# A change to a kernel

A Trainium2 kernel in Tile. Each change is traced through the code before it is run; then its result is given, and at the end why.

## The inputs

From the reference program:

~~~python
D_MODEL = 2048
BATCH = 1
SEQ = 512
DEPTH = 1
HG_HEADS = 8
HG_DK = 128
HG_DV = 128
HG_WIDTH = HG_HEADS * HG_DK
HG_CHUNK = 64
AT_HEADS = 16
AT_KV_HEADS = 4
AT_HEAD_DIM = 64
AT_GROUP = AT_HEADS // AT_KV_HEADS
AT_WIDTH = AT_HEADS * AT_HEAD_DIM
KV_WIDTH = AT_KV_HEADS * AT_HEAD_DIM
WINDOW = 128
BLOCK = 128
N_BUCKETS = 32
MAX_EXACT = N_BUCKETS // 2
MAX_DISTANCE = 128
D_FF = 4 * D_MODEL
N_BRANCH = 2
EPS = 1e-6
NEG_INF = -1e30
IN_WIDTH = 4 * HG_WIDTH + AT_WIDTH + 2 * KV_WIDTH + N_BRANCH * D_MODEL
IN_OFFSETS = (
    HG_WIDTH,
    2 * HG_WIDTH,
    3 * HG_WIDTH,
    4 * HG_WIDTH,
    4 * HG_WIDTH + AT_WIDTH,
    4 * HG_WIDTH + AT_WIDTH + KV_WIDTH,
    4 * HG_WIDTH + AT_WIDTH + 2 * KV_WIDTH,
    4 * HG_WIDTH + AT_WIDTH + 2 * KV_WIDTH + D_MODEL,
)
kernel_name = "hgrn2_swa_sink_gated_hybrid_block"
_first_inputs = setup_inputs
_narrow_inputs = setup_inputs
~~~

The reference program's inputs, by name, type and shape:

~~~text
x: float32 [1, 512, 2048]
c: float32 [1, 2048]
w_ada: float32 [1, 2048, 12288]
b_ada: float32 [1, 12288]
norm1_g: float32 [1, 2048]
norm2_g: float32 [1, 2048]
w_in: float32 [1, 2048, 9728]
hg_lb_logits: float32 [2, 1024]
hg_out_norm_g: float32 [1, 128]
q_norm_g: float32 [1, 64]
k_norm_g: float32 [1, 64]
attn_sinks: float32 [1, 16]
rel_bias_table: float32 [32, 16]
w_branch_hg: float32 [1, 1024, 2048]
w_branch_attn: float32 [1, 1024, 2048]
w_out: float32 [1, 2048, 2048]
w_ff1: float32 [1, 2048, 8192]
w_ff2: float32 [1, 8192, 2048]
~~~

## The kernel

This version passes the check below. Parts that the changes do not touch are left out, as marked.

~~~python
import math
from contextlib import ExitStack
import numpy as np
import concourse.bass as bass
import concourse.tile as tile
from concourse import mybir
from concourse._compat import with_exitstack
F32 = mybir.dt.float32
F32R = mybir.dt.float32r
AF = mybir.ActivationFunctionType
ALU = mybir.AluOpType
AX = mybir.AxisListType
PSUM = bass.MemoryType.PSUM
P = 128
T = 512
D = 2048
KT = 16
NH = 8
EPS = 1e-6
G0 = 12
# ... lines 21 to 33 stand in the diff
WT = 7 * 2 * P
MLP = ("B", "S")
MID = ("O", "L")
class Plan:
    def __init__(self):
        self.clk = {"PE": 0.0, "DVE": 0.0, "ACT": 0.0}
        self.last = 0.0
        self.gens = []
        self.live = {}
    def op(self, eng, ns):
        now = self.clk["PE"]
        t = max(self.clk[eng], now if eng != "PE" else 0.0) + ns
        self.clk[eng] = t
        self.last = max(self.last, t + 200.0)
    def spawn(self, gen, rank=1):
        self.gens.append([rank, len(self.gens), 0.0, gen])
        self.gens.sort(key=lambda e: (e[0], e[1]))
    def drive(self, lag=2500.0):
        progress = True
        while progress:
            progress = False
            for e in list(self.gens):
                now = self.clk["PE"]
                if e[2] > now or max(self.clk["DVE"], self.clk["ACT"]) > now + (lag if e[0] < 9 else 1000.0):
                    continue
                self.last = now
                try:
                    r = next(e[3])
                    e[2] = now + 1.0 if r == "wait" else 0.0 if r == "go" else self.last + 600.0
                except StopIteration:
                    self.gens.remove(e)
                    r = None
                progress = progress or r != "wait"
                if r != "wait":
                    break
    def until(self, cond):
        n = 0
        while not cond():
            self.drive()
            if not cond():
                self.clk["PE"] += 200.0
# ... lines 75 to 82 stand in the diff
    fst = ctx.enter_context(tc.tile_pool(name="fst", bufs=1))
    act = ctx.enter_context(tc.tile_pool(name="act", bufs=1))
    cst = ctx.enter_context(tc.tile_pool(name="cst", bufs=1))
    tiny = ctx.enter_context(tc.tile_pool(name="tiny", bufs=1))
    psA = ctx.enter_context(tc.tile_pool(name="psA", bufs=NACC, space=PSUM))
    psM = ctx.enter_context(tc.tile_pool(name="psM", bufs=NMX, space=PSUM))
    dram = ctx.enter_context(tc.tile_pool(name="dram", bufs=1, space=bass.MemoryType.DRAM))
    cst.tile([P, FILL], F32, name="fill")
    late = ctx.enter_context(ExitStack())
    pools = {"mid": late.enter_context(tc.tile_pool(name="mid", bufs=1))}
    def home(tag):
        return pools["mlp"] if tag in MLP else pools["mid"] if tag in MID else act
    uid = [0]
    def nm(s):
        uid[0] += 1
        return f"{s}_{uid[0]}"
    def free_size(ap):
        n = 1
        for s in ap.shape[1:]:
            n *= s
        return n
    def tt(out, in0, in1, op):
        nc.vector.tensor_tensor(out=out, in0=in0, in1=in1, op=op)
        pl.op("DVE", free_size(out) * 1.04 + 70)
    def stt(out, in0, scalar, in1, op0, op1):
        nc.vector.scalar_tensor_tensor(out=out, in0=in0, scalar=scalar, in1=in1, op0=op0, op1=op1)
        pl.op("DVE", free_size(out) * 1.04 + 70)
# ... lines 110 to 119 left out
    SETS = {AF.Exp: 6, AF.Ln: 6, AF.Sigmoid: 2}
# ... lines 121 to 126 left out
    def sact(out, in_, func, **kw):
        need = SETS.get(func)
        c = free_size(out) * 0.833 + 100 + (93 if "accum_out" in kw else 0)
        if need is not None:
            act_set(need)
        nc.scalar.activation(out=out, in_=in_, func=func, **kw)
        pl.op("ACT", c)
# ... lines 134 to 139 left out
    def take(tag, shape=None, dt=F32, name=None):
        pl.live[tag] = pl.live.get(tag, 0) + 1
        return home(tag).tile(shape or [P, T], dt, tag=tag, bufs=BUFS[tag], name=nm(name or tag))
    def drop(tag, n=1):
        pl.live[tag] -= n
        assert pl.live[tag] >= 0, tag
    def room(tag, n=1):
        return pl.live.get(tag, 0) + n <= (NMX if tag == "mx" else BUFS[tag])
    def need(tag, n=1):
        while not room(tag, n):
            yield "wait"
    def mx():
        pl.live["mx"] = pl.live.get("mx", 0) + 1
        return psM.tile([P, T], F32, tag="mx", name=nm("mx"))
    def acc():
        return psA.tile([P, T], F32, tag="acc", name=nm("acc"))
    def small(n=4):
        return tiny.tile([P, n], F32, tag="s", bufs=8, name=nm("s"))
    def cload(name, shape, src, dt=F32):
# ... lines 159 to 165 left out
        SP.dma_start(out=t, in_=xT[:, kt, :])
# ... lines 167 to 207 left out
    def split(src, hi, lo):
        sact(hi, src, AF.Copy)
        tt(lo, src, hi.bitcast(F32), ALU.subtract)
    def mm3(ps, whi, wlo, x, first, last):
        mm(ps, whi, x[0], first, False)
        mm(ps, whi, x[1], False, False)
        mm(ps, wlo, x[0], False, last)
# ... lines 215 to 219 left out
        sact(w, ps, AF.Ln, bias=eps, scale=s)
        sact(y, w, AF.Exp, scale=-0.5)
# ... lines 222 to 225 left out
        for _ in gen:
            pass
    items = []
    loads = []
    def add_load(src, n):
        loads.append((src, n))
        return len(loads) - 1
    def add_item(ld, c0, w, emit, pre=None, post=None, prep=None):
        items.append((ld, c0, w, emit, pre, post, prep or split_plain))
    def wt():
        return act.tile([P, WT], F32R, tag="wt", bufs=BUFS["wt"], name=nm("wt"))
    def split_plain(raw):
        t = wt()
        hi, lo = t[:, 0:T], t[:, T:2 * T]
        split(raw, hi, lo)
        return hi, lo
    def add_tile(srcs, xs, post, pre=None):
        cell = {}
        nk = 8 * len(srcs)
        for hf, src in enumerate(srcs):
            ld = add_load(src, 1024)
            for q in range(2):
                k0 = hf * 8 + q * 4
                def emit(hi, lo, k0=k0):
                    x = xs(k0 + 4)
                    if k0 == 0:
                        cell["ps"] = acc()
                    for k in range(4):
                        mm3(cell["ps"], hi[:, k * P:(k + 1) * P], lo[:, k * P:(k + 1) * P], x[k0 + k], k0 + k == 0,
                            k0 + k == nk - 1)
                        if k == 1:
                            pl.drive()
                end = k0 + 4 == nk
                add_item(ld, q * T, T, emit, pre if k0 == 0 else None, (lambda: post(cell["ps"])) if end else None)
    def ready(tiles):
        def get(k):
            pl.until(lambda: len(tiles) >= k)
            return tiles
        return get
    def halves(w, n):
        return [w[n, :, 0:1024], w[n, :, 1024:2048]]
    ahead_of = {}
    doubled = set()
    todo = []
    state = {"load": 0, "split": 0, "item": 0}
    raws = {}
    wts = {}
    def pump_loads():
# ... lines 274 to 280 stand in the diff
                n -= 2 * P
                raw = raw[:, 0:n]
                full, src = src, src[:, 0:n]
# ... lines 284 to 290 stand in the diff
                            in_=full[:, None, 3 * c:4 * c].to_broadcast([P, 2, c]), accum_op=ALU.add)
                raw = (raw, s, tag)
            raws[state["load"]] = raw
            state["load"] += 1
    def pump_splits(upto):
        while state["split"] < min(upto + 1, len(items)):
            ld, c0, w, *_, prep = items[state["split"]]
            wts[state["split"]] = prep(raws[ld][:, c0:c0 + w]) if prep is split_plain else prep(*raws[ld])
            state["split"] += 1
    def step(ahead=AHEAD, drive=True):
        i = state["item"]
        state["item"] += 1
        pump_loads()
        pump_splits(i + ahead_of.get(i, ahead))
        pump_loads()
        _, _, _, emit, pre, post, _ = items[i]
        if pre:
            pre()
        emit(*wts.pop(i))
        if post:
            post()
        if todo:
            todo.pop(0)()
        if drive:
            pl.drive()
    def ada_step(a, raw, kt):
        if kt == 0:
            ts(a, raw, c_act[:, 0:1], ALU.mult)
        else:
            stt(a, raw, c_act[:, kt:kt + 1], a, ALU.mult, ALU.add)
# ... lines 321 to 323 left out
    def ada_acc():
        return pools["mid"].tile([P, T], F32, tag="aa", bufs=1, name=nm("aa"))
    def ada_rest():
        n = 0
        raw = []
        def fetch(n):
            while len(raw) < min(n + BUFS["ada"], 256):
                t = pools["mid"].tile([P, T], F32, tag="ada", bufs=BUFS["ada"], name=nm("ada"))
                SP.dma_start(out=t, in_=wada2[len(raw)])
                raw.append(t)
        fetch(0)
        for g in range(4):
            for q in range(4):
                cb = ada_acc()
                SP.dma_start(out=cb, in_=bass.AP(cd.tensor, cd.offset + T * q, [[0, P], [1, T]]))
                lead = state["item"] + 2
                while state["item"] < lead:
# ... lines 341 to 354 stand in the diff
                tt(t, t, adaq[:, :, q], ALU.add)
            tt(adaT[:, d], t, adaT[:, d], ALU.add)
            yield
    h = []
    ev = {}
    def evac_to(key, tag, func):
        def post(ps):
            pl.until(lambda: room(tag))
            t = take(tag)
            sact(t, ps, func)
            ev[key] = t
        return post
    def evac_silu(key, tag):
        def post(ps):
            pl.until(lambda: room(tag))
            t = take(tag)
            sact(t, ps, AF.Sigmoid)
            tt(t, ps, t, ALU.mult)
            ev[key] = t
        return post
# ... lines 375 to 377 left out
    def start_evac(i, j, ps):
        last = j == KT // 2 - 1
# ... lines 380 to 407 left out
    held = {}
    for j in range(KT // 2):
        for g in range(G0 // 2):
            if g % 2 == 0:
                ld = add_load(wg0[j, g // 2], 1024)
            def emit(hi, lo, j=j, g=g):
                for s in range(2):
                    i = 2 * g + s
                    if i not in HELD:
                        ps = mx()
                    elif j == 0:
                        ps = held[i] = acc() if i in HELD[:NACC] else mx()
                    else:
                        ps = held[i]
                    stop = i not in HELD or j == KT // 2 - 1
                    for k in range(2):
                        c = slice((2 * s + k) * P, (2 * s + k + 1) * P)
                        mm3(ps, hi[:, c], lo[:, c], h[2 * j + k], (i not in HELD or j == 0) and k == 0, stop and k == 1)
                    start_evac(i, j, ps)
            add_item(ld, (g % 2) * T, T, emit)
    n_start = len(items)
    widx = [0]
    def next_win():
        n = widx[0]
        widx[0] += 1
        return halves(win, n)
    hx = ready(h)
    for hd in range(NH):
        if hd == 2:
            for kk in akeys:
                add_tile(next_win(), hx, evac_to((1, kk), "O", AF.Copy))
        for kk in ("f", "q", "v", "g"):
# ... lines 440 to 442 left out
            if kk == "f":
                add_tile(next_win(), hx, evac_to(key, "C", AF.Sigmoid))
            elif kk == "v":
                add_tile(next_win(), hx, evac_to(key, "C", AF.Copy))
            else:
                add_tile(next_win(), hx, evac_silu(key, "C"))
    n_mix = len(items)
    m = {}
# ... lines 451 to 463 stand in the diff
            if br == 0:
                pl.until(lambda: room("C"))
                m[n] = take("C")
                tt(m[n], ps, s, ALU.mult)
            else:
# ... lines 469 to 474 stand in the diff
        return post
    def split_raw(src, dst):
        for t in src:
            yield from need("O", 2)
            hi, lo = take("O", dt=F32R), take("O", dt=F32R)
            split(t, hi, lo)
            drop("O")
            dst.append((hi, lo))
            yield
    def split_hg():
        yield from split_raw(ohg, xb[1])
    def split_m():
        for n in range(KT):
            while n not in msdone:
                yield "wait"
            hi, lo = take("A", dt=F32R), take("A", dt=F32R)
            split(m[n], hi, lo)
            drop("C")
# ... lines 493 to 512 stand in the diff
    def xload(n):
        def pre():
            xr[n] = take("T")
            SP.dma_start(out=xr[n], in_=xT[:, n, :])
        return pre
    def out_post(n):
        def post(ps):
            t = take("C")
            stt(t, ps, adaT[:, 32 + n:33 + n], xr.pop(n), ALU.mult, ALU.add)
            drop("T")
            x1.append(t)
            if n == 0:
                sqs["a"] = take("T")
                sact(sqs["a"], t, AF.Square)
            else:
                sq = take("T")
                sact(sq, t, AF.Square)
                tt(sqs["a"], sqs["a"], sq, ALU.add)
                drop("T")
            if n == KT - 2:
                pl.until(lambda: not pl.gens)
                late.close()
                pools["mlp"] = late.enter_context(tc.tile_pool(name="mlp", bufs=1))
                stt(G2, adaT[:, 64:80], 1.0, g2_sb, ALU.add, ALU.mult)
            if n == 4:
                act_set(6)
# ... lines 539 to 550 stand in the diff
            mm3(ps[:, c], hi[:, k * P:(k + 1) * P], lo[:, k * P:(k + 1) * P], part(mg[4 * q + k], c), q + k == 0,
                q + k == 6)
    def x1_half(c, ps):
        stt(x1[-1][:, c], ps[:, c], adaT[:, 47:48], sqs["x"][:, c], ALU.mult, ALU.add)
        sact(sqs["q"][:, c], x1[-1][:, c], AF.Square)
    def sum_half(c):
# ... lines 557 to 560 left out
    def make_h2(kt, c=slice(0, T)):
        scale_h2(kt, c)
        shift_h2(kt, c)
    def scale_h2(kt, c=slice(0, T)):
        if kt == len(h2):
            h2.append((take("A", dt=F32R), take("A", dt=F32R)))
# ... lines 567 to 570 left out
    def shift_h2(kt, c=slice(0, T)):
        hi, lo = part(h2[kt], c)
# ... lines 573 to 575 left out
        stt(lo, t[:, c], b, hi.bitcast(F32), ALU.add, ALU.subtract)
# ... lines 577 to 582 left out
    def last_emit(q):
        def emit(hi, lo):
            a, b = HALF
            i = state["item"]
            kept.append((hi, lo))
            pl.until(lambda: len(mg) >= 4 * q + 4)
            if q == 0:
                sqs["pa"], sqs["pb"] = acc(), acc()
            out_part(q, a, sqs["pa"])
            if q < 3:
                return
            sqs["q"] = take("T")
            x1_half(a, sqs["pa"])
            drop("A", 32)
            out_part(0, b, sqs["pb"])
            pump_splits(i)
            sum_half(a)
            sqs["r"], sqs["w"] = take("T"), take("T")
            norm_half(a)
            out_part(1, b, sqs["pb"])
            make_h2(0, a)
            pump_splits(i + 1)
            out_part(2, b, sqs["pb"])
            out_part(3, b, sqs["pb"])
            x1_half(b, sqs["pb"])
            drop("T")
            make_h2(1, a)
            kept.clear()
# ... lines 611 to 621 left out
    def first_emit(kt):
        def emit(hi, lo):
# ... lines 624 to 668 left out
    for kt in range(KT):
        if kt % 2 == 0:
            ld = add_load(wfg[kt // 2], 1024)
# ... lines 672 to 676 left out
    tb = {}
# ... lines 678 to 692 left out
        tb[j] = [x, y]
# ... lines 694 to 696 left out
        hi, lo = take("B", dt=F32R), take("B", dt=F32R)
# ... lines 698 to 701 left out
        tb[j] = [x, (z[:, 0, :], z[:, 1, :]), (hi[:, a], lo[:, a]), (hi[:, b], lo[:, b])]
    def t_last(j):
        a, b = HALF
        hi, lo = part(h2[2 * j], b)
        split(tb[j][0][:, a], hi, lo)
        drop("T")
        tb[j][0] = (hi, lo)
    def hidden(r, g):
        hi, lo = take("B", dt=F32R), take("B", dt=F32R)
        split(r, hi, lo)
        drop("T")
        a_t[g].append((hi, lo))
# ... lines 714 to 718 left out
    def ff1_post(g):
        def post(ps):
            hidden(relu2(ps), g)
        return post
    waiting = []
    def split_waiting(g):
        rs = list(waiting)
        waiting.clear()
        if rs:
            todo.append(lambda: [hidden(r, g) for r in rs])
    def ff2_post(g, n):
        def post(ps):
            stt(x1[n], ps, adaT[:, 80 + n:81 + n], x1[n], ALU.mult, ALU.add)
            if g == NG - 1:
                SP.dma_start(out=outT[n], in_=x1[n])
            if n == KT - 1:
# ... lines 735 to 797 stand in the diff
            sact(r0, r0, AF.Square)
            sact(r1[:, a], e2[:, 0, :], AF.Relu, scale=-1.0)
            sact(r1[:, b], e1[:, 1, :], AF.Relu, scale=-1.0)
# ... lines 801 to 816 stand in the diff
            while todo:
                todo.pop(0)()
        for n in range(KT):
            if n % 2 == 0:
                ld = add_load(wff2[g, n // 2], 1024)
            early = g == NG - 1 and n < 4
            def part2(n, ks):
                hi, lo, ps = kept2[n]
                for k in ks:
                    mm3(ps, hi[:, k * P:(k + 1) * P], lo[:, k * P:(k + 1) * P], a_t[g][k], k == 0, k == 3)
            def emit(hi, lo, n=n, early=early, part2=part2):
                kept2[n] = (hi, lo, mx() if n < 3 and not early or early and n == 3 else acc())
                if not early:
                    pl.until(lambda: len(a_t[g]) == GF)
                    part2(n, range(4))
                    return
                part2(n, range(2))
                if n == 0:
                    flush()
                if n == 3:
                    for m in range(4):
                        part2(m, range(2, 4))
            def post(n=n, early=early):
                for m in range(4) if early else (n,):
                    ff2_post(g, m)(kept2.pop(m)[2])
                    if m == 3 and early or m < 3 and not early:
                        drop("mx")
# ... lines 844 to 848 left out
    def tiles45(i):
        def post(ps):
            waiting.append(relu2(ps))
            if i == 1:
                rest = lambda: None
                todo.append(lambda: (t_last(0), t_last(1)))
                for j in range(2, KT // 2):
                    if j == 6:
                        todo.extend([rest] * (16 - len(todo)))
                    if j > 5:
                        todo.append(lambda j=j: (t_sums(j), t_split(j), t_last(j)))
                    else:
                        todo.extend([lambda j=j: (t_sums(j), t_split(j)), lambda j=j: t_last(j), rest])
# ... lines 862 to 893 left out
    def startup():
        nf = [0]
        raw = {}
# ... lines 897 to 903 left out
        ps = mx()
# ... lines 905 to 915 left out
        r1, w = take("T"), take("T")
# ... lines 917 to 922 left out
        cell = {}
# ... lines 924 to 949 left out
        def make_h(j):
# ... lines 951 to 956 left out
            for kt in (c0, c0 + 1):
# ... lines 958 to 963 left out
                else:
                    stt(t, t, s, r1, ALU.mult, ALU.mult)
                    sact(hi, t, AF.Identity, bias=b)
                    stt(lo, t, b, hi.bitcast(F32), ALU.add, ALU.subtract)
                drop("C")
                h.append((hi, lo))
# ... lines 970 to 978 left out
        for j in range(8):
            if j == 6:
                mask_load()
            for g in range(G0 // 2):
                step(2, drive=False)
                if j < 7:
                    for r in SCH[g]:
                        if r < 4:
                            ada_round(j + 1, r)
                        elif r == 4:
                            ada_end(j + 1)
                        else:
# ... lines 991 to 997 stand in the diff
        sq, y = take("L"), take("L")
        sact(sq, raw, AF.Square)
        yield
        p2 = mx()
        mm(p2, bones, sq)
# ... lines 1003 to 1005 left out
        stt(raw, raw, kg_sb, y, ALU.mult, ALU.mult)
        drop("L", 2)
    def q_rstd(tiles, out):
        yield from need("L", 4)
        yield from need("mx")
        p2 = mx()
        sqs4 = []
        for t in tiles:
            sqs4.append(take("L"))
# ... lines 1015 to 1019 left out
        drop("L", 4)
        yield
        yield from need("L")
        sq = take("L")
# ... lines 1024 to 1038 left out
        sact(y, y, AF.Exp, scale=-0.5)
# ... lines 1040 to 1045 left out
    def att_unit(c, n, i, st):
# ... lines 1047 to 1060 left out
        m22, es22 = (t.rearrange("q (a b) -> q a b", b=2) for t in (m4, es))
# ... lines 1062 to 1074 left out
        for j in range(4):
            L = ls[j // 2][:, j % 2, 0:w]
# ... lines 1077 to 1080 left out
        for j in range(4):
            L = ls[j // 2][:, j % 2, 0:w]
# ... lines 1083 to 1113 left out
    def attention(c):
        st = {}
        for kk in akeys:
            while (c, kk) not in ev:
                yield "wait"
# ... lines 1119 to 1128 left out
        def v_nat():
# ... lines 1130 to 1134 left out
            sact(vT.rearrange("p (n c) -> p n c", c=P), pst.rearrange("p (n c) -> p n c", c=P), AF.Copy)
            drop("mx")
        def part(g):
            yield from g
            fin.append(1)
        for g in (k_norm(kn), v_nat(), q_rstd(qn, rq)):
            pl.spawn(part(g), 2)
        while len(fin) < 3:
            yield "wait"
        vn = vT.rearrange("p (n c) -> p n c", c=P)
        yield from need("O", 4)
        o = [take("O") for _ in range(4)]
        oat.extend(o)
        st.update(q=qn, k=kn, vn=vn, rq=rq, bias=bias, o=o)
        st["done"] = 0
        def unit(n, i):
            yield from att_unit(c, n, i, st)
            st["done"] += 1
        for i in range(8):
            while st["done"] < i - 1:
                yield "wait"
            pl.spawn(unit(i // 2, i % 2), 2)
# ... lines 1157 to 1164 stand in the diff
        hgc["m"] = take("L", [P, P], mybir.dt.uint32)
        G.dma_start(out=hgc["m"], in_=mask_d)
    def hg_consts():
        vcopy(mask, hgc["m"])
        drop("L")
        hgc["rmask"] = take("C")
        nc.vector.memset(hgc["rmask"], 1.0)
        nc.vector.memset(hgc["rmask"].rearrange("p (n c) -> p n c", c=64)[:, :, 0:1], 0.0)
        hgc["smz"] = take("C", [P, 4, P])
        nc.vector.memset(hgc["smz"], 0.0)
        hgc["kez"] = take("C", [P, 8, 64])
# ... lines 1176 to 1179 left out
    def hgrn(hd):
        def wait(k):
            while (k, hd) not in ev:
                yield "wait"
        yield from wait("f")
        f = ev["f", hd]
        yield from need("C")
        yield from need("T")
        k, f2 = take("C"), take("T")
# ... lines 1189 to 1194 left out
        sact(f2, f2, AF.Ln, scale=2.0 ** 64)
# ... lines 1196 to 1204 left out
        b3 = chunks(b)
# ... lines 1206 to 1209 left out
        sact(bm, bm, AF.Exp, scale=-1.0)
        sact(bl, bl, AF.Exp, scale=-1.0)
        sact(b, b, AF.Exp)
        yield
        yield from wait("q")
        while hgc["kfree"] < hd:
            yield "wait"
# ... lines 1217 to 1240 left out
        while hgc["sfree"] < hd:
            yield "wait"
# ... lines 1243 to 1250 left out
        yield from wait("v")
# ... lines 1252 to 1306 left out
        sact(y, y, AF.Exp, scale=-0.5)
# ... lines 1308 to 1312 left out
        tt(sq, po, y[:, :, None].to_broadcast([P, 4, P]), ALU.mult)
        drop("mx")
        yield
        yield from need("mx")
# ... lines 1317 to 1320 left out
        yield from wait("g")
        yield from need("O")
        t = take("O")
        stt(t, po, hgg_sb, ev["g", hd], ALU.mult, ALU.mult)
        drop("mx")
        drop("C")
        ohg.append(t)
        if hd == NH - 1:
            drop("C", 3)
    ctx.enter_context(tc.manual_schedule())
    startup()
    assert state["item"] == n_start
    hg_consts()
    pl.spawn(attention(0), 2)
    for hd in range(NH):
# ... lines 1336 to 1345 stand in the diff
    a, b = _AQ + (8 * c + j) * 64, _AQ + (8 * c + 4 + j) * 64
    return list(range(a, a + 64)) + list(range(b, b + 64))
def _bucket(dist):
    n = np.maximum(dist, 0)
    nf = np.maximum(n, 1).astype(np.float32)
    large = 16 + (np.log(nf / np.float32(16)) / np.float32(math.log(8.0)) * np.float32(16)).astype(np.int32)
    return np.where(n < 16, n, np.minimum(large, 31))
def kernel(**inputs):
    import concourse.bacc as _bacc
    import concourse.tile as _tile
    from concourse.bass_utils import run_bass_kernel_spmd as _run
    I = {k: np.asarray(v) for k, v in inputs.items()}
    cc = np.ascontiguousarray
# ... lines 1359 to 1364 stand in the diff
    a1 = cc(w_ada[:, 0:4096].reshape(KT, P, 2, 8, 256).transpose(3, 0, 1, 2, 4).reshape(8, KT, P, 512))
    a2 = cc(w_ada[:, 4096:].reshape(KT, 4, 32, 4, 16, P).transpose(3, 1, 4, 5, 2, 0).reshape(256, P, T))
    w_in = I["w_in"][0]
    r = lambda a, n=P: list(range(a, a + n))
    att = [[r(_AK + 128 * c), r(_AV + 128 * c)] + [_aq_cols(c, j) for j in range(4)] for c in range(2)]
    tiles = list(att[0])
    for hd in range(NH):
        if hd == 2:
            tiles += att[1]
        tiles += [r(o + 128 * hd) for o in (_HF, _HQ, _HI, _HG)]
# ... lines 1375 to 1381 stand in the diff
            rows += [q - _AQ for q in _aq_cols(c, j)]
    wbat = kxn(I["w_branch_attn"][0][rows])
    wbhg = kxn(I["w_branch_hg"][0])
# ... lines 1385 to 1393 stand in the diff
    dist = u - 127
    valid = (dist >= 0) & (dist < 128)
    onehot = (np.arange(32)[:, None] == _bucket(np.where(valid, dist, 0))[None, :]).astype(np.float32)
    neg = np.where(valid, np.float32(0), np.float32(-1e30))[None, :].repeat(16, 0).astype(np.float32)
    s_i, c_i = np.arange(P)[:, None], np.arange(P)[None, :]
    mask = ((s_i // 64 == c_i // 64) & (s_i <= c_i)).astype(np.uint32)
    arrays = {
        "xT": cc(I["x"][0].T.reshape(KT, P, T).transpose(1, 0, 2)),
        "cT": chans(I["c"][0]),
# ... lines 1403 to 1409 stand in the diff
        "kgT": cc(np.tile(I["k_norm_g"][0], 2).reshape(P, 1)),
        "sinks": cc(I["attn_sinks"]),
        "table": cc(I["rel_bias_table"]),
        "ident": np.eye(P, dtype=np.float32),
        "mask": mask, "onehot": onehot, "neg": neg,
    }
    nc = _bacc.Bacc("TRN2", target_bir_lowering=False, num_devices=1, dynamic_dma_scratch_size=1024)
    args = [nc.dram_tensor(n, a.shape, mybir.dt.from_np(a.dtype), kind="ExternalInput").ap() for n, a in arrays.items()]
    args.append(nc.dram_tensor("outT", (KT, P, T), F32, kind="ExternalOutput").ap())
    with _tile.TileContext(nc) as tc:
        tile_block(tc, *args)
    r = _run(nc, [arrays], core_ids=[0])
    y = r.results[0]["outT"]
    return cc(np.asarray(y).reshape(D, T).T.reshape(1, T, D))
~~~

## The check

Each version is built for the chip and then run in the instruction-level simulator with its race detector on. The run must end, and the outputs must be finite and agree with the reference within bounds. A version can fail by a data race, a semaphore race, a deadlock, NaN or inf, wrong values, a read of memory that it has not written, or a refusal by the build. The simulator fills memory that was never written with NaN and refuses most reads of bytes that still belong to an earlier tile. Tile gives a tile its slot at its first write; tiles of one tag take their slots in the order in which the code first writes them, while other ready work may be reordered; a deadlock over slots is found when the kernel is built. The race detector takes semaphore waits and drains, with what follows from them, as order. Queue order serves between TensorE's matmuls and transposes, except in the row-tile case below; on another engine it does not order a compute instruction's write after an earlier compute instruction's read, whatever the distance. It also counts as data races, when nothing orders them, two engines on one PSUM bank and 32-partition quadrant, reads included; two matmuls from different row tiles of one tiling mode into one bank and quadrant; and two Pool instructions in which different Q7 cores both read or both write the same 16 partitions, the cores being counted from each operand's start partition. A wait on an engine's compute instruction covers its earlier compute instructions. Most reads of SBUF or PSUM bytes last written under another tensor's name are refused, padding included.

## Change 1, to the kernel above

~~~diff
--- before.py
+++ after.py
@@ -21,13 +21,13 @@
 HELD = (0, 2, 4, 8)
 GF = 4
 AHEAD = 2
-PACE = 1.35
+PACE = 1.0
 NACC = 3
 NMX = 5
 NADA = 12
 FIRST = ("ident", "adaT")
 FILL = 288
-SKEW = (1, 3)
+NCG = 8
 NDV = 4
 SCH = ((0,), (1,), (2, 3), (4, 5), (), ())
 BUFS = {"A": 32, "O": 25, "C": 16, "T": 6, "L": 5, "ada": 3, "raw": 3, "wt": 4, "B": 32, "S": 2}
@@ -75,8 +75,8 @@
             n += 1
             assert n < 5000, "stuck"
 @with_exitstack
-def tile_block(ctx, tc, xT, cT, wada1, wada2, badaT, g1T, g2T, wg0, win, wbat, wbhg, wout, wfg, wfp, wst,
-               wff2, lbT, hggT, qgT, kgT, sinks, table, ident_d, mask_d, onehot_d, neg_d, outT):
+def tile_block(ctx, tc, xT, cT, wada1, wada2, badaT, g1T, g2T, wg0, win, wgt, wbat, wbhg, wout, wfg, wfp,
+               wst, wff2, lbT, hggT, qgT, kgT, sinks, table, ident_d, mask_d, onehot_d, neg_d, outT):
     nc = tc.nc
     pl = Plan()
     PE, G, SP = nc.tensor, nc.gpsimd, nc.sync
@@ -274,7 +274,8 @@
         done = items[state["split"]][0] if state["split"] < len(items) else len(loads)
         while state["load"] < len(loads) and state["load"] < done + BUFS["raw"]:
             src, n = loads[state["load"]]
-            if state["load"] in doubled and not room("S") and not room("T", 5):
+            slot = "S" if "mlp" in pools else "L"
+            if state["load"] in doubled and not room(slot) and not room("T", 5):
                 return
             raw = act.tile([P, n], F32, tag="raw", bufs=BUFS["raw"], name=nm("raw"))
             if state["load"] in doubled:
@@ -284,7 +285,7 @@
             SP.dma_start(out=raw, in_=src)
             if state["load"] in doubled:
                 c = 2 * P
-                tag = "S" if room("S") else "T"
+                tag = slot if room(slot) else "T"
                 s = take(tag)
                 SP.dma_start(out=s, in_=src[:, 0:2 * c])
                 G.dma_start(out=s.rearrange("p (n c) -> p n c", c=c),
@@ -341,14 +342,14 @@
                     yield "wait"
                 for i in range(16):
                     fetch(n)
-                    while state["item"] < n_start + PACE * n or 0 < len(mg) < KT:
+                    while state["item"] < n_start + PACE * n:
                         yield "wait"
                     t = raw[n]
                     nc.vector.scalar_tensor_tensor(out=t, in0=t, scalar=1.0, in1=cb, op0=ALU.mult, op1=ALU.mult,
                                                    accum_out=adaq[:, i, q:q + 1])
                     pl.op("DVE", 680)
                     n += 1
-                    yield
+                    yield "go"
             d = slice(32 + 16 * g, 48 + 16 * g)
             t = adaq[:, :, 0]
             for q in range(1, 4):
@@ -451,13 +452,26 @@
     sig = {}
     xb = {0: [], 1: []}
     mg = []
+    sigd = {(br, n): dram.tile([P, T], F32, name=f"sig{br}_{n}") for br in range(2) for n in range(KT)}
     def gate_post(br, n):
         def post(ps):
             pl.until(lambda: room("T"))
             t = take("T")
             sact(t, ps, AF.Sigmoid)
-            sig[br, n] = t
+            def spill():
+                SP.dma_start(out=sigd[br, n], in_=t)
+                drop("T")
+            todo.append(spill)
         return post
+    def sig_load(k):
+        def pre():
+            for i in range(k, min(k + 3, 2 * KT)):
+                if i not in fetched and (i == k or room("T", 2)):
+                    fetched.add(i)
+                    t = sig[i // KT, i % KT] = take("T")
+                    SP.dma_start(out=t, in_=sigd[i // KT, i % KT])
+        return pre
+    fetched = set()
     def branch_post(br, n):
         def post(ps):
             s = sig.pop((br, n))
@@ -469,6 +483,8 @@
                 tt(s, ps, s, ALU.mult)
                 tt(m[n], m[n], s, ALU.add)
             drop("T")
+            if br == 1:
+                msdone[n] = True
             if (br, n) == (0, KT - 1):
                 drop("O", 16)
                 pl.spawn(split_hg(), 0)
@@ -493,20 +509,169 @@
             mg.append((hi, lo))
             yield
     msdone = {}
-    def gates_done(ps):
-        gate_post(1, KT - 1)(ps)
+    HALF = [slice(0, T // 2), slice(T // 2, T)]
+    hb = {}
+    hbdone = set()
+    att_done = []
+    def part(xs, c):
+        return xs[0][:, c], xs[1][:, c]
+    def full(xs):
+        t = take("T")
+        tt(t, xs[0].bitcast(F32), xs[1].bitcast(F32), ALU.add)
+        return t
+    def two(tag):
+        z = take(tag, [P, 2, T // 2], F32R)
+        return z[:, 0, :], z[:, 1, :]
+    def h_blocks():
+        a, b = HALF
+        while len(att_done) < 2:
+            yield "wait"
+        homes = ["O"] * 9 + ["L"] * 3 + ["C"] * 15
+        for j in range(KT // 2):
+            own = j < 3
+            tags = [homes.pop(0) for _ in range(4 if own else 3)]
+            while "C" in tags and len(ohg) < NH:
+                yield "wait"
+            for tag in set(tags):
+                yield from need(tag, tags.count(tag))
+            yield from need("T", 4)
+            e, o = full(h[2 * j]), full(h[2 * j + 1])
+            x, y = take("T"), take("T")
+            tt(x[:, a], e[:, b], e[:, a], ALU.subtract)
+            tt(x[:, b], x[:, a], o[:, b], ALU.subtract)
+            tt(y[:, a], e[:, b], o[:, b], ALU.subtract)
+            tt(y[:, b], o[:, b], o[:, a], ALU.subtract)
+            tt(y[:, b], y[:, b], x[:, a], ALU.subtract)
+            drop("T", 2)
+            yield
+            hi, lo = take(tags[0], dt=F32R), take(tags[1], dt=F32R)
+            split(y, hi, lo)
+            t2 = two(tags[2])
+            split(x[:, b], *t2)
+            t1 = None
+            if own:
+                t1 = two(tags[3])
+                split(x[:, a], *t1)
+            drop("T", 2)
+            hb[j] = [t1, t2, (hi[:, a], lo[:, a]), (hi[:, b], lo[:, b])]
+            if own:
+                hbdone.add(j)
+            yield
+        for j in range(3, KT // 2):
+            while state["item"] < last_plain + j // 2 + 2:
+                yield "wait"
+            yield from need("T")
+            e = full(h[2 * j])
+            tt(e[:, a], e[:, b], e[:, a], ALU.subtract)
+            hb[j][0] = part(h[2 * j], b)
+            split(e[:, a], *hb[j][0])
+            drop("T")
+            hbdone.add(j)
+            yield
+    B22, B11, B12, S1, S3, S2, S4 = range(0, WT, 2 * P)
+    def split_seven(raw, s13, tag):
+        hi, lo = wt(), wt()
+        s24 = take("T")
+        drop("T")
+        c = 2 * P
+        sact(hi[:, 0:3 * c], raw[:, 0:3 * c], AF.Copy)
+        tt(s24[:, 0:c], s13[:, 0:c], raw[:, c:2 * c], ALU.add)
+        tt(s24[:, c:2 * c], s24[:, 0:c], raw[:, 2 * c:3 * c], ALU.add)
+        sact(hi[:, 3 * c:5 * c], s13, AF.Copy)
+        sact(hi[:, 5 * c:7 * c], s24, AF.Copy)
+        tt(lo[:, 0:3 * c], raw[:, 0:3 * c], hi[:, 0:3 * c].bitcast(F32), ALU.subtract)
+        tt(lo[:, 3 * c:5 * c], s13, hi[:, 3 * c:5 * c].bitcast(F32), ALU.subtract)
+        tt(lo[:, 5 * c:7 * c], s24, hi[:, 5 * c:7 * c].bitcast(F32), ALU.subtract)
+        drop(tag)
+        return hi, lo
+    def add_seven(srcs, blocks, now, joined, done=None):
+        cell = {}
+        def take_banks():
+            pl.until(lambda: room("mx", 4 if now else 1))
+            if now:
+                cell["b"] = [mx() for _ in range(4)]
+            else:
+                cell["b"] = [mx()] + [acc() for _ in range(3)]
+        def unit(u):
+            def emit(hi, lo):
+                a, b = HALF
+                if u == 0:
+                    take_banks()
+                b0, b1, b2, b3 = cell["b"]
+                for kp in range(2):
+                    j = 2 * u + kp
+                    m11, m21, m22, t1, t2, t3, t4 = blocks(j)
+                    first, last = j == 0, j == KT // 2 - 1
+                    for ps, c, w, x in ((b0, a, B11, m11), (b1, a, B12, m21), (b1, b, S2, t2), (b2, a, S3, t3),
+                                        (b2, b, S1, t1), (b3, a, B22, t4), (b3, b, S4, m22)):
+                        w += kp * P
+                        mm3(ps[:, c], hi[:, w:w + P], lo[:, w:w + P], x, first and c is a,
+                            last and (c is b or ps is b0))
+                    if kp == 0:
+                        pl.drive()
+            return emit
+        def sums1():
+            b0, b1, _, _ = cell["b"]
+            pl.until(lambda: room("T", 2))
+            e1 = cell["e1"] = take("T", [P, 2, T // 2])
+            e2 = cell["e2"] = take("T", [P, 2, T // 2])
+            sact(e2[:, 0, :], b0[:, HALF[0]], AF.Copy)
+            tt(e1, b1.rearrange("p (n c) -> p n c", n=2), e2[:, 0:1, :].to_broadcast([P, 2, T // 2]), ALU.add)
+        def sums2():
+            e1, e2, b2 = cell["e1"], cell["e2"], cell["b"][2].rearrange("p (n c) -> p n c", n=2)
+            tt(e2, e1[:, 1:2, :].to_broadcast([P, 2, T // 2]), b2, ALU.subtract)
+            tt(e1[:, 1, :], e2[:, 0, :], b2[:, 1, :], ALU.subtract)
+        def sums3():
+            e1, e2, b3 = cell["e1"], cell["e2"], cell["b"][3].rearrange("p (n c) -> p n c", n=2)
+            tt(e2, e2, b3, ALU.add)
+            drop("mx", 4 if now else 1)
+            joined(e1, e2)
+        def post():
+            todo.extend([sums1, sums2, sums3])
+            if done:
+                done()
+        for u in range(4):
+            ahead_of[len(items)] = 1 if u < 3 else 2
+            ld = add_load(srcs[u], 1024)
+            doubled.add(ld)
+            add_item(ld, 0, 1024, unit(u), None, post if u == 3 else None, split_seven)
+    def gate_blocks(j):
+        a, b = HALF
+        pl.until(lambda: j in hbdone)
+        e, o = h[2 * j], h[2 * j + 1]
+        return [part(e, a), part(o, a), part(o, b)] + hb[j]
+    def gate_joined(k):
+        def joined(e1, e2):
+            a, b = HALF
+            d0, d1 = (sigd[i // KT, i % KT] for i in (k, k + 1))
+            sact(e1[:, 0, :], e1[:, 0, :], AF.Sigmoid)
+            sact(e2[:, 0, :], e2[:, 0, :], AF.Sigmoid, scale=-1.0)
+            sact(e1[:, 1, :], e1[:, 1, :], AF.Sigmoid, scale=-1.0)
+            sact(e2[:, 1, :], e2[:, 1, :], AF.Sigmoid)
+            def spill():
+                for d, c, t in ((d0, a, e1[:, 0, :]), (d1, a, e2[:, 0, :]), (d1, b, e1[:, 1, :]), (d0, b, e2[:, 1, :])):
+                    SP.dma_start(out=d[:, c], in_=t)
+                drop("T", 2)
+            todo.append(spill)
+        return joined
+    def gates_done():
         drop("A", 32)
-        pl.spawn(split_m(), 0)
+        drop("O", 9)
+        drop("L", 3)
+        drop("C", 15)
+        pl.spawn(split_raw(oat, xb[0]), 0)
+        pl.spawn(split_m(), 1)
+    for k in range(NCG):
+        last_plain = len(items)
+        add_tile(next_win(), hx, gate_post(k // KT, k % KT))
+    for k in range(NCG, 2 * KT, 2):
+        add_seven([wgt[(k - NCG) // 2, u] for u in range(4)], gate_blocks, k % 4 == 0, gate_joined(k),
+                  gates_done if k == 2 * KT - 2 else None)
+    oat = []
+    msdone = {}
     for br, wb in ((0, wbat), (1, wbhg)):
-        for n in range(KT + SKEW[br]):
-            if n < KT:
-                add_tile(next_win(), hx, gates_done if (br, n) == (1, KT - 1) else gate_post(br, n))
-            if n >= SKEW[br]:
-                def post(ps, br=br, n=n - SKEW[br]):
-                    branch_post(br, n)(ps)
-                    if br == 1:
-                        msdone[n] = True
-                add_tile([wb[n - SKEW[br]]], ready(xb[br]), post)
+        for n in range(KT):
+            add_tile([wb[n]], ready(xb[br]), branch_post(br, n), sig_load(KT * br + n))
     x1 = []
     xr = {}
     sqs = {}
@@ -539,12 +704,9 @@
         return post
     for n in range(KT - 1):
         add_tile(halves(wout, n), ready(mg), out_post(n), xload(n))
-    HALF = [slice(0, T // 2), slice(T // 2, T)]
     h2 = []
     bare = {}
     kept = []
-    def part(xs, c):
-        return xs[0][:, c], xs[1][:, c]
     def out_part(q, c, ps):
         hi, lo = kept[q]
         for k in range(4):
@@ -735,63 +897,14 @@
                 drop("B", 2 * GF)
                 split_waiting(g + 1)
         return post
-    B22, B11, B12, S1, S3, S2, S4 = range(0, WT, 2 * P)
-    def split_seven(raw, s13, tag):
-        hi, lo = wt(), wt()
-        s24 = take("T")
-        drop("T")
-        c = 2 * P
-        sact(hi[:, 0:3 * c], raw[:, 0:3 * c], AF.Copy)
-        tt(s24[:, 0:c], s13[:, 0:c], raw[:, c:2 * c], ALU.add)
-        tt(s24[:, c:2 * c], s24[:, 0:c], raw[:, 2 * c:3 * c], ALU.add)
-        sact(hi[:, 3 * c:5 * c], s13, AF.Copy)
-        sact(hi[:, 5 * c:7 * c], s24, AF.Copy)
-        tt(lo[:, 0:3 * c], raw[:, 0:3 * c], hi[:, 0:3 * c].bitcast(F32), ALU.subtract)
-        tt(lo[:, 3 * c:5 * c], s13, hi[:, 3 * c:5 * c].bitcast(F32), ALU.subtract)
-        tt(lo[:, 5 * c:7 * c], s24, hi[:, 5 * c:7 * c].bitcast(F32), ALU.subtract)
-        drop(tag)
-        return hi, lo
+    def hidden_blocks(j):
+        a, b = HALF
+        pl.until(lambda: len(tb.get(j, ())) == 4 and isinstance(tb[j][0], tuple))
+        e, o = h2[2 * j], h2[2 * j + 1]
+        return [part(e, a), part(o, a), part(o, b)] + tb[j]
     def seven_pair(p, now):
-        g = p // 2
-        cell = {}
-        def take_banks():
-            if now:
-                cell["b"] = [mx() for _ in range(4)]
-            else:
-                cell["b"] = [mx()] + [acc() for _ in range(3)]
-        def unit(u):
-            def emit(hi, lo):
-                a, b = HALF
-                if u == 0:
-                    take_banks()
-                b0, b1, b2, b3 = cell["b"]
-                for kp in range(2):
-                    j = 2 * u + kp
-                    pl.until(lambda: len(tb.get(j, ())) == 4 and isinstance(tb[j][0], tuple))
-                    e, o = h2[2 * j], h2[2 * j + 1]
-                    t1, t2, t3, t4 = tb[j]
-                    first, last = j == 0, j == KT // 2 - 1
-                    for ps, c, w, x in ((b0, a, B11, part(e, a)), (b1, a, B12, part(o, a)), (b1, b, S2, t2),
-                                        (b2, a, S3, t3), (b2, b, S1, t1), (b3, a, B22, t4), (b3, b, S4, part(o, b))):
-                        w += kp * P
-                        mm3(ps[:, c], hi[:, w:w + P], lo[:, w:w + P], x, first and c is a,
-                            last and (c is b or ps is b0))
-            return emit
-        def sums1():
-            b0, b1, _, _ = cell["b"]
-            e1 = cell["e1"] = take("T", [P, 2, T // 2])
-            e2 = cell["e2"] = take("T", [P, 2, T // 2])
-            sact(e2[:, 0, :], b0[:, HALF[0]], AF.Copy)
-            tt(e1, b1.rearrange("p (n c) -> p n c", n=2), e2[:, 0:1, :].to_broadcast([P, 2, T // 2]), ALU.add)
-        def sums2():
-            e1, e2, b2 = cell["e1"], cell["e2"], cell["b"][2].rearrange("p (n c) -> p n c", n=2)
-            tt(e2, e1[:, 1:2, :].to_broadcast([P, 2, T // 2]), b2, ALU.subtract)
-            tt(e1[:, 1, :], e2[:, 0, :], b2[:, 1, :], ALU.subtract)
-        def sums3():
+        def joined(e1, e2):
             a, b = HALF
-            e1, e2, b3 = cell["e1"], cell["e2"], cell["b"][3].rearrange("p (n c) -> p n c", n=2)
-            tt(e2, e2, b3, ALU.add)
-            drop("mx", 4 if now else 1)
             r0, r1 = take("T"), take("T")
             sact(r0[:, a], e1[:, 0, :], AF.Relu)
             sact(r0[:, b], e2[:, 1, :], AF.Relu)
@@ -801,16 +914,10 @@
             sact(r1, r1, AF.Square)
             drop("T", 2)
             if now:
-                todo.extend([lambda: hidden(r0, g), lambda: hidden(r1, g)])
+                todo.extend([lambda: hidden(r0, p // 2), lambda: hidden(r1, p // 2)])
             else:
                 waiting.extend([r0, r1])
-        def post():
-            todo.extend([sums1, sums2, sums3])
-        for u in range(4):
-            ahead_of[len(items)] = 1 if u < 3 else 2
-            ld = add_load(wst[p - 3, u], 1024)
-            doubled.add(ld)
-            add_item(ld, 0, 1024, unit(u), None, post if u == 3 else None, split_seven)
+        add_seven([wst[p - 3, u] for u in range(4)], hidden_blocks, now, joined)
     def ff2_group(g):
         kept2 = {}
         def flush():
@@ -991,7 +1098,6 @@
                             make_h(j + 1)
         drop("T")
         drop("L")
-    oat = []
     def k_norm(raw):
         yield from need("L", 3)
         yield from need("mx")
@@ -1157,8 +1263,7 @@
         while st["done"] < 8:
             yield "wait"
         drop("O", 4 + 6)
-        if c == 1:
-            yield from split_raw(oat, xb[0])
+        att_done.append(c)
     ohg = []
     hgc = {}
     def mask_load():
@@ -1336,10 +1441,11 @@
         pl.spawn(hgrn(hd), 3 if hd < 2 else 4)
         if hd == 1:
             pl.spawn(attention(1), 3)
+    pl.spawn(h_blocks(), 5)
     pl.spawn(ada_rest(), 9)
     while state["item"] < len(items):
-        if state["item"] == n_mix:
-            pl.until(lambda: len(oat) == 8)
+        if state["item"] == n_mix + 4 * NCG:
+            pl.until(lambda: len(att_done) == 2)
         step()
 _HQ, _HF, _HI, _HG, _AQ, _AK, _AV, _GH, _GA = 0, 1024, 2048, 3072, 4096, 5120, 5376, 5632, 7680
 def _aq_cols(c, j):
@@ -1359,6 +1465,11 @@
     def kxn(w):
         k, n = w.shape
         return cc(w.reshape(k // P, P, n // P, P).transpose(2, 1, 0, 3).reshape(n // P, P, k))
+    def sevens(w):
+        n = w.shape[1] // (2 * P)
+        blk = w.reshape(4, 2, 2, P, n, 2, P)
+        return cc(np.stack([blk[:, :, c, :, :, r] for r, c in ((1, 1), (0, 0), (0, 1), (1, 0))])
+                  .transpose(4, 1, 3, 0, 2, 5).reshape(n, 4, P, 1024))
     def chans(v):
         return cc(v.reshape(-1, P).T)
     w_ada = I["w_ada"][0]
@@ -1375,7 +1486,8 @@
     tiles += [r(_GA + 128 * n) for n in range(KT)] + [r(_GH + 128 * n) for n in range(KT)]
     wg0 = cc(w_in[:, sum(tiles[:G0], [])].reshape(8, 2, P, G0 // 4, 4, P).transpose(0, 3, 2, 4, 1, 5)
              .reshape(8, G0 // 4, P, 1024))
-    win = kxn(w_in[:, sum(tiles[G0:], [])])
+    win = kxn(w_in[:, sum(tiles[G0:NCG - 2 * KT], [])])
+    wgt = sevens(w_in[:, sum(tiles[NCG - 2 * KT:], [])])
     rows = []
     for c in range(2):
         for j in range(4):
@@ -1385,9 +1497,7 @@
     wout = kxn(I["w_out"][0])
     w1 = I["w_ff1"][0]
     wfp = kxn(w1[:, GF * P:6 * P])
-    blk = w1.reshape(4, 2, 2, P, 32, 2, P)[:, :, :, :, 3:]
-    wst = cc(np.stack([blk[:, :, c, :, :, r] for r, c in ((1, 1), (0, 0), (0, 1), (1, 0))])
-             .transpose(4, 1, 3, 0, 2, 5).reshape(29, 4, P, 1024))
+    wst = sevens(w1[:, 6 * P:])
     wfg = cc(w1[:, :GF * P].reshape(8, 2, P, GF * P).transpose(0, 2, 1, 3).reshape(8, P, 2 * GF * P))
     wff2 = cc(I["w_ff2"][0].reshape(16, 4, P, 8, 2, P).transpose(0, 3, 2, 4, 1, 5).reshape(16, 8, P, 1024))
     u = np.arange(383)
@@ -1403,7 +1513,7 @@
         "wada1": a1, "wada2": a2,
         "badaT": chans(I["b_ada"][0]),
         "g1T": chans(I["norm1_g"][0]), "g2T": chans(I["norm2_g"][0]),
-        "wg0": wg0, "win": win, "wbat": wbat, "wbhg": wbhg, "wout": wout, "wfg": wfg, "wfp": wfp, "wst": wst, "wff2": wff2,
+        "wg0": wg0, "win": win, "wgt": wgt, "wbat": wbat, "wbhg": wbhg, "wout": wout, "wfg": wfg, "wfp": wfp, "wst": wst, "wff2": wff2,
         "lbT": cc(I["hg_lb_logits"].reshape(2, NH, P).transpose(2, 0, 1)),
         "hggT": cc(I["hg_out_norm_g"].reshape(P, 1)),
         "qgT": cc(np.tile(I["q_norm_g"][0], 2).reshape(P, 1)),
~~~

### Trace

1. The hunks, in order.
- Constants: `PACE` becomes 1.0, `SKEW` goes, `NCG = 8` arrives. `BUFS` is unchanged.
- `tile_block` gains the argument `wgt`.
- `pump_loads`: a doubled load takes tag `L` while the pool `mlp` is not open, else `S`.
- `ada_rest`: the `mg` condition goes, and `yield` becomes `yield "go"`.
- Gates: results go to 32 DRAM tiles `sigd` through `T` tiles and come back by `sig_load`. `branch_post` sets `msdone`.
- New `h_blocks`, `add_seven`, `gate_blocks`, `gate_joined`. `split_seven` moves up. Gates 8 to 31 become 12 seven-product pairs. Tags: `O`, `L`, `C`, `T`, `wt`, `mx`, `acc`.
- `HALF` and `part` move. `seven_pair` now uses `add_seven`.
- `oat` moves, attention no longer splits it, and `att_done` is added.
- Main loop: spawns `h_blocks`; the wait moves to item `n_mix + 32`.
- Host: `sevens`, `win`, `wgt`, `wst`.

2. Host indices. `tiles` has 6 + 32 + 6 + 32 = 76 entries. `win` is `tiles[12:-24]`, 40 tiles; the mixer uses 32 and the plain gates 8. `wgt` has 24 tiles, 12 pairs, and k = 8, 10, ..., 30 gives indices 0 to 11. `_GA` tiles come first, matching `br = 0` and `wbat`. `w1[:, 6 * P:]` holds 7424 columns, 29 pairs, the old count. The argument order agrees with `arrays`. This closes.

3. Is the seven-product algebra right for the gates? Write A = W00, B = W01, C = W10, D = W11. The weights are S1 = C+D, S3 = A+C, S2 = A+C+D, S4 = A+B+C+D. In `h_blocks`, t1 = eb-ea, t2 = t1-ob, t3 = eb-ob, t4 = ob-oa-t1. `e1[0]` is A·ea + B·oa, out0 in half a. `e2[0]` is S2·t2 + A·ea - S3·t3 + D·t4, which reduces to -(C·ea + D·oa). `e2[1]` reduces to A·eb + B·ob. `e1[1]` reduces to -(C·eb + D·ob). `gate_joined` negates exactly `e2[:, 0, :]` and `e1[:, 1, :]`, and stores them in d1 halves a and b. `e2[:, 1, :]` goes to d0 half b. All signs and places agree.

4. PSUM flags. In each of b1, b2, b3 the half-a product of j = 0 comes first with the first flag, and half b follows without it. The Trainium skill's PSUM page says the first flag clears the bits of the whole 2 KiB bank, so half b overwrites at its first visit and adds later. No other group opens in those banks meanwhile. `sums1` reads only `HALF[0]` of b0, the half that was written.

5. Banks. k = 8 takes 4 `mx`, k = 10 takes 1 `mx` and 3 `acc`, and k = 12 takes 4 `mx` again. `todo` pops `sums1` at u = 3, `sums2` at the next u = 0 and `sums3` at the next u = 1. At the u = 0 of k = 12 one `mx` is live, so `room("mx", 4)` holds with 5. Can branch tile 0 block on `acc`? Its first `acc` needs b1's slot, whose read in `sums1` was traced in the previous step; the next ones follow `sums2` and `sums3`. This closes.

6. In-place t1. For j >= 3 `split(e[:, a], *hb[j][0])` writes half b of `h[2j]`. Does a plain gate still read it? `last_plain` is the first item of gate 7, whose items +0 to +3 read h in fours. j = 3 needs item +3, so step +2 is running, and h[6] was read in step +1. j = 4 needs +4, and h[8] was read in +2. j = 7 needs +5, and h[14] was read in +3. Phase one, which reads the full h for every j, ends before this loop starts. Seven items read only half a of e. The guard `state["item"] < last_plain + j // 2 + 2` closes it.

7. Slots. `homes` holds 9 + 3 + 15 = 27 entries; j < 3 takes 12 and j = 3 to 7 takes 15. `O`: 8 `oat`, 8 `ohg` and 9 make 25, the limit. `C`: 15 of 16, after `len(ohg) == NH`, with `drop("C", 3)` following in the same resumption. After `gates_done` `O` is at 16; splitting `oat` ends at 24 with peak 25. `m` takes 16 `C` from an emptied tag.

8. `L` has 5. With three in `hb[2]`, two remain for doubled loads. At u = 3 two splits run in one step and need two raws; the two `L` slots supply them, and `T` is a fallback. Could the loads take three `L` before `h_blocks` reaches j = 2? The first doubled loads come near item `n_mix + 30`. For j = 0 to 2 `h_blocks` needs attention finished and room in its tags, and attention's data was there from head 2 on. The planner would have to be far behind; this is a timing exposure, not shown to happen.

9. `wt` has 4 slots and u = 3 splits two items ahead, so three items want six tiles. The first write for item i+2 waits for the matmuls of item i. That blocks only if item i needs later ACT or DVE work. The t1 of j = 6 and 7 is permitted from step +4, with drives in steps +4, +5 and +6 before step +7 needs it. Later pairs need nothing new. The exposure is again on the planner clock.

10. `T` has 6. `sums1` waits for two. A pair holds 2 until its spill three steps later. `split_seven` adds a transient 1, and a load falls back to `T` only with `room("T", 5)`. `h_blocks` asks for 4 and holds 2 over its yield, before the first pair's sums. `sig_load` looks ahead only with `room("T", 2)`; at branch 0 it reaches 5. In the MLP, `joined` already needs two more `T` beyond e1 and e2, so the new wait for two is weaker than what follows it.

11. DRAM tiles. Each `sigd` tile is fully written: one DMA for plain gates, four halves for pairs. The last spill is traced at branch item 2; tiles 30 and 31 are loaded much later. Each tile carries its own name, and the tracked dependency orders the read behind the write. They sit in a comprehension, with no variable name to share.

12. `ada_rest`. Items from `n_start` to the close are about 128 + 32 + 48 + 64 + 60 = 332, and 256 rows at `PACE` 1.0 need 256 items. With the old 1.35 they would need 346, so a smaller constant is required and 1.0 is sufficient. `adaT[:, 32:48]` needs only the first 64 rows. `late.close()` still waits for `not pl.gens`.

13. Scope. `full` inside `pump_loads` is local; `part` inside `attention` is local. The second `msdone = {}` is set before any item runs. `oat` exists before `attention(0)`. No doubled MLP load is within three loads of the pool switch, because `wfg` and `wfp` lie between.

14. Weighing. No certain fault was found. The riskiest new access is the in-place t1 in half b of `h[2j]`, closed by the item guard of step 6. What remains is slot pressure in `L` and `wt` if the planner lags, which would appear as a deadlock. The forecast is that the version passes.

Verdict before the run: it passes the check (chance of passing: 79 in 100).

### Result

The version deadlocked.

~~~text
DeadlockException: Deadlock detected!
Tile wt_1369_7094 (needed by I-7097, InstActivation from kernel.py::132) is waiting for a slot of tag 'wt' of pool 'act' (bufs=4); all of that tag's slots are held by wt_1360_7020, wt_1361_7021, wt_1366_7083, wt_1367_7084.
Tile raw_1374_7110 (needed by I-7111, InstDMACopy from kernel.py::285) is waiting for a slot of tag 'raw' of pool 'act' (bufs=3); all of that tag's slots are held by raw_1356_6965, raw_1363_7031, raw_1372_7105.
If the tiles on a line above must be live at the same time, raise bufs= for their tag or give some of them another tag.
  line 1529, in kernel: with _tile.TileContext(nc) as tc:
~~~

## Trying a fix

Step 9 found it. wt_1360/1361 belong likely to the first pair's u = 3, wt_1366/1367 and wt_1369 to the next two items. ACT stalls in I-7097 before the outstanding t1 split those matmuls need. That step must look one item ahead; raw_1374 follows.

~~~diff
--- before.py
+++ after.py
@@ -632,5 +632,5 @@
                 done()
         for u in range(4):
-            ahead_of[len(items)] = 1 if u < 3 else 2
+            ahead_of[len(items)] = 1 if u < 3 or len(items) < last_plain + 8 else 2
             ld = add_load(srcs[u], 1024)
             doubled.add(ld)
~~~

Item last_plain + 7 now splits only its successor, whose two wt slots come from u = 2, already traced. A t1 split forced by pl.until then has no blocked activation in front of it. Later pairs have all blocks and keep two ahead. The next u = 0 splits u = 1 as usual, so no raw is missing. Left over are the L, T and C pressures behind this point, which the deadlock may have hidden. Chance of passing: 77 in 100.

The patched version passed the check.

The run confirms that one look-ahead item fewer at the first pair's u = 3 removes the deadlock, which is found at the build; the version then passed in the simulator and was not run on a chip. The patch cures the fault. It gives up one overlap: the split of the next pair's u = 1 moves one step later, at that one item. The try's "as usual" is therefore wrong here: elsewhere, where a seven-product pair directly follows another, its u = 0 finds u = 1 already split. The last plain item still asks for five `wt` tiles, and later pairs that another pair directly follows ask for six. Both pass, since the matmuls that they wait for have their operands already issued.

## Why change 1 failed

The rule that decides the case comes from the check's text and the message: a tile gets its slot at its first write, and a cycle over slots fails the build. `step` calls `pump_splits` before `emit`, so a split that needs the current item's slots is safe only if everything those matmuls read is issued already or can still be written without waiting behind that split. In the kernel before the change the same u = 3 line was protected, because the blocks came from `todo`, which `step` pops and `drive` never does.

On a chip. The build stops while the instructions are being ordered, so no program exists and nothing reaches a chip.

The trace in hindsight. The forecast was wrong. Step 9 found the place: six tiles for four slots, blocking "only if item i needs later ACT or DVE work". It then relied on "with drives in steps +4, +5 and +6", taking permission to run as having run, and left an exposure "on the planner clock". Step 14 named the deadlock that could follow, but ranked the in-place t1 as riskier and forecast a pass.

The code guarantees no such progress. `h_blocks` is spawned at rank 5, `drive` skips generators when the DVE or ACT clock is past the lag, and the `until` inside `gate_blocks` exists because blocks may be missing at `emit`.

Step 9 also passed over the last plain item, where the default `AHEAD` of 2 asks for 1 + 2 + 2 = 5 tiles. The patched version keeps that request and passes: besides its own weights, already split, a plain gate's matmuls read only `h`, which was issued long before. Its sentence "Later pairs need nothing new" held as well, since they still look two items ahead at u = 3.

To carry over. When a prefetch may want more slots than its tag has, check whether the current item's consumer may still need work that is issued after the prefetch and that runs on the prefetching engine or waits for it. If it may, for example through a generator driven inside `emit`, and `tc.manual_schedule()` fixes that engine's order, either issue that work before the prefetch or make the prefetch fit the slots without the current item's release.
